# Transformer block with attention, bidirectional state-space mixing and routed experts

A Trainium2 kernel in Tile, and a series of changes to it. Each change is traced through the code, then its result is given.

The kernel projects 512 tokens through `w_in` and runs a bidirectional state-space branch and an eight-head attention. It then mixes both through gates and output projections and sends the result to sixteen routed experts. Weights and activations are split into `hi` and `lo` parts, and `mm3` sums three matmuls per product in PSUM, whose eight 2 KiB banks per partition, as the PSUM page of the Trainium skill gives them, are shared by the tags `mm`, `sc`, `tp` and `ac` as 2, 3, 2 and 1. The projection of the x, z and gate columns is a generator, `stream`, that emits one `mm3` per unit; `fill` interleaves these units with the other phases, and each unit is followed by a `tick()` that issues the work queued with `defer` that is then due. Since dependencies are derived from the order in which the code emits reads and writes, the tick arithmetic decides whether a write stands ahead of its reader and how many slots of a tag are held at once.

## The inputs

The reference program's inputs, by name, type and shape:

~~~text
x: float32 [1, 512, 1024]
norm_mix_w: float32 [1, 1024]
w_in: float32 [1, 1024, 4112]
b_gate: float32 [1, 2048]
q_norm_w: float32 [1, 64]
k_norm_w: float32 [1, 64]
w_attn_o: float32 [1, 512, 1024]
conv_w: float32 [1, 7, 768]
conv_b: float32 [1, 768]
dt_bias: float32 [1, 2, 8]
a_log: float32 [1, 2, 8]
d_skip: float32 [1, 8]
ssd_norm_w: float32 [1, 512]
w_ssd_o: float32 [1, 512, 1024]
w_out: float32 [1, 1024, 1024]
norm_ffn_w: float32 [1, 1024]
w_router_group: float32 [1, 1024, 4]
b_router_group: float32 [1, 4]
w_router_expert: float32 [1, 1024, 16]
b_router_expert: float32 [1, 16]
w1: float32 [1, 16, 1024, 512]
w3: float32 [1, 16, 1024, 512]
w2: float32 [1, 16, 512, 1024]
~~~

## The kernel

This version passes the check below. Parts that the changes do not touch are left out, as marked.

~~~python
import math
from contextlib import ExitStack
import numpy as np
import concourse.bass as bass
import concourse.tile as tile
from concourse import mybir
from concourse._compat import with_exitstack
F32 = mybir.dt.float32
F32R = mybir.dt.float32r
BF16 = mybir.dt.bfloat16
I32 = mybir.dt.int32
AF = mybir.ActivationFunctionType
ALU = mybir.AluOpType
AX = mybir.AxisListType
PSUM = bass.MemoryType.PSUM
P = 128
S = 512
D = 1024
NT = S // P
KD = D // P
NH = 8
HD = 64
NE = 16
DE = 512
EPS = 1e-6
C_ID, C_TF, C_TB, C_TS, C_IO = 0, 128, 256, 384, 512
C_TOK = 640
C_TC = 644
C_COS = 652
C_SIN = C_COS + 256
C_N = C_SIN + 256
NB_RAW, NB_WHL = 3, 2
NA8, NA4, NA2 = 4, 8, 9
NE4, NE4B, NE4C = 16, 8, 1
NG, AHEAD = 3,2
HP = 100000
SK = (1, 2, 3, 4, 5, 6, 2)
SB = 3
ORD = "z0 z1 x4 x5 z2 x0 x1 z3 x2 x3"
P_A = (10, 3, 3, 2, 2, 2, 4, 2)
SPL = 2
F_C = 4
F_D = 4
F_E = 1.5
PSB = {"mm": 2, "sc": 3, "tp": 2, "ac": 1}
CAP, OVF = 96, 104
R_CW, R_CB, R_BG, R_SN, R_NF, R_N = 32, 74, 80, 96, 100, 108
def constants():
    c = np.zeros((P, C_N), np.float32)
    p = np.arange(P)
    c[:, C_ID:C_ID + P] = np.eye(P)
    c[:, C_TF:C_TF + P] = p[:, None] <= p[None, :]
    c[:, C_TB:C_TB + P] = p[:, None] >= p[None, :]
    c[:, C_TS:C_TS + P] = p[:, None] < p[None, :]
    c[:, C_IO:C_IO + P] = p[None, :]
    for t in range(NT):
        c[:, C_TOK + t] = t * P + p
        c[:, C_TC + 2 * t] = p
        c[:, C_TC + 2 * t + 1] = t * P
    tok = np.arange(S)
    half = HD // 2
    inv = (np.float32(10000.0) ** (-np.arange(0, half, 2, dtype=np.float32) / np.float32(half))).astype(np.float32)
    ang_r = (tok // 64).astype(np.float32)[:, None] * inv[None, :]
    ang_c = (tok % 64).astype(np.float32)[:, None] * inv[None, :]
    cos = np.concatenate([np.cos(ang_r)] * 2 + [np.cos(ang_c)] * 2, axis=1)
    sin = np.concatenate([-np.sin(ang_r), np.sin(ang_r), -np.sin(ang_c), np.sin(ang_c)], axis=1)
# ... lines 67 to 70 left out
def tile_block(ctx: ExitStack, tc: tile.TileContext, x, norm_mix_w, w_in, b_gate, q_norm_w, k_norm_w,
# ... lines 72 to 75 left out
    V, A, T, G = nc.vector, nc.scalar, nc.tensor, nc.gpsimd
    x, out = x[0], out[0]
    ctx.enter_context(tc.manual_schedule(engines={nc.sync.engine}))
    cp = ctx.enter_context(tc.tile_pool(name="cp", bufs=1))
    tiny = ctx.enter_context(tc.tile_pool(name="tiny", bufs=2))
    rawp = ctx.enter_context(tc.tile_pool(name="rawp", bufs=NB_RAW))
    whl = ctx.enter_context(tc.tile_pool(name="whl", bufs=NB_WHL))
    psp = ctx.enter_context(tc.tile_pool(name="psp", bufs=2, space=PSUM))
# ... lines 84 to 86 left out
    def bank(tag, nm):
        return psp.tile([P, 512], F32, tag=tag, name=nm, bufs=PSB[tag])
    def pool(name, side=None):
        st = ExitStack()
        p = st.enter_context(tc.tile_pool(name=name, bufs=1, side=side, reuse_waits="tile"))
        return p, st
    def alloc(pl_, tag, kb, bufs):
        def f(nm, dt=F32, pat=None, **kw):
            t_ = pl_.tile([P, kb * 256], dt, tag=tag, name=nm, bufs=bufs)
            return t_.rearrange(pat, **kw) if pat else t_
        return f
    def rsqrt(y, v, n, nm, tmp=None):
        if tmp is None:
            t = tiny.tile([P, n], I32, tag="rq_t%d" % n, name=nm + "_t")
            a = tiny.tile([P, n], F32, tag="rq_a%d" % n, name=nm + "_a")
        else:
            t, a = tmp
        V.tensor_scalar(t, v.bitcast(I32), 1, None, op0=ALU.logical_shift_right)
        V.tensor_scalar(y.bitcast(I32), t, -1, 0x5F3759DF, op0=ALU.mult, op1=ALU.add)
        for _ in range(3):
            V.tensor_tensor(a, y, y, op=ALU.mult)
            V.scalar_tensor_tensor(a, a, -0.5, v, op0=ALU.mult, op1=ALU.mult)
            V.scalar_tensor_tensor(y, a, 1.5, y, op0=ALU.add, op1=ALU.mult)
    def split(hi, lo, src):
        A.activation(hi, src, AF.Copy)
        V.tensor_tensor(lo, src, hi.bitcast(F32), op=ALU.subtract)
    wpools, wcount = [whl], [0]
    r4 = alloc(rawp, "raw", 4, NB_RAW)
    def hl_pair(nm):
        wp = wpools[wcount[0] % len(wpools)]
        wcount[0] += 1
        return [wp.tile([P, 1024], F32R, tag=x_, name=nm + "_" + x_) for x_ in ("hi", "lo")]
    def wsplit(raw, k, n, nm, after=None):
        hi, lo = [t_[:, :k * n].rearrange("p (k n) -> p k n", k=k) for t_ in hl_pair(nm)]
        if after:
            with tc.issue_after(after[0].ins):
                A.activation(hi, raw, AF.Copy)
            with tc.issue_after(after[1].ins):
                V.tensor_tensor(lo, raw, hi.bitcast(F32), op=ALU.subtract)
        else:
            with tc.high_priority(HP):
                split(hi, lo, raw)
        return hi, lo
    def piece(k, n, nm, parts):
        raw = rawp.tile([P, 1024], F32, tag="raw", name=nm + "_r")[:, :k * n].rearrange("p (k n) -> p k n", k=k)
        for (a, b, s) in parts:
            nc.sync.dma_start(raw[:, :, a:b], s)
        return wsplit(raw, k, n, nm)
    def mm3(ps, lh, ll, rh, rl, first, last):
        T.matmul(ps, lhsT=lh, rhs=rh, start=first, stop=False)
        T.matmul(ps, lhsT=lh, rhs=rl, start=False, stop=False)
        T.matmul(ps, lhsT=ll, rhs=rh, start=False, stop=last)
    gp, gp_x = pool("gp")
    g8 = alloc(gp, "g8", 8, 4)
    qp, qp_x = pool("qp")
    hp, hp_x = pool("hp", "right")
    h8 = alloc(hp, "h8", 8, 4)
    ap1, ap1_x = pool("ap1")
    a8 = alloc(ap1, "a8", 8, NA8)
    a4 = alloc(ap1, "a4", 4, NA4)
    def a2(nm, dt=F32, pat=None, **kw):
        t_ = ap1.tile([P, 520], dt, tag="a2", name=nm, bufs=NA2)[:, 0:512]
        return t_.rearrange(pat, **kw) if pat else t_
    b2, b4 = a2, a4
    xp2 = [a8("x%d" % i, F32, "p (t d) -> p t d", t=2) for i in range(2)]
    nx = a8("nx", F32, "p (t d) -> p t d", t=2)
# ... lines 153 to 156 left out
    def load_x(t):
        xt = xp2[t // 2][:, t % 2, :]
        nc.sync.dma_start(xt, x[t * P:(t + 1) * P, :])
        xts.append(xt)
    KV_K = (0, 3, 6, 8)
    load_x(0)
    load_x(1)
    for k0, k1 in zip(KV_K[:-1], KV_K[1:]):
        raw = r4("kv_r%d" % k0)[:, :(k1 - k0) * 272].rearrange("p (k n) -> p k n", n=272)
        nc.sync.dma_start(raw[:, :, 0:256], w_in_v[:, k0:k1, 512:768])
        nc.sync.dma_start(raw[:, :, 256:272], w_in_v[:, k0:k1, 2048:2064])
        kvraw.append(raw)
    nc.scalar.dma_start(nmw, norm_mix_w[0].partition_broadcast(P))
    cst = cp.tile([P, C_COS], F32, name="cst")
# ... lines 171 to 175 left out
    identr = cp.tile([P, P], F32R, name="identr")
    ones = cp.tile([P, P], F32, name="ones")
    G.memset(ones, 1.0)
    rows = cp.tile([P, P], F32, name="rows")
    G.memset(rows, 0.0)
    pc = cp.tile([P, R_N], F32, name="pc")
    prm = cp.tile([P, 180], F32, name="prm")
    for a, b, s in ((0, 16, dt_bias), (16, 32, a_log), (32, 96, q_norm_w), (96, 160, k_norm_w),
                    (160, 164, b_router_group), (164, 180, b_router_expert)):
        s = s[0] if len(s.shape) == 2 else s[0].rearrange("a b -> (a b)")
        G.dma_start(prm[:, a:b], s.partition_broadcast(P))
    wr = cp.tile([P, KD, 20], F32, name="wr")
# ... lines 188 to 192 left out
    qkr = [qp.tile([P, 640], F32, tag="qk", name="qk%d" % t, bufs=4) for t in range(NT)]
    v_s = qp.tile([P, NT, 2, P], F32R, tag="v_s", name="v_s")
    dtr = cp.tile([P, NT, 16], F32, name="dtr")
    kvw, qw = [], []
    def tok_weights():
        for k0, k1, raw in zip(KV_K[:-1], KV_K[1:], kvraw):
            n = (k1 - k0) * 272
            pair = hl_pair("kv%d" % k0) if k1 < KD else [kvl[:, 0:n], kvl[:, n:2 * n]]
            pair = [t_[:, :n].rearrange("p (k n) -> p k n", n=272) for t_ in pair]
            split(pair[0], pair[1], raw)
            kvw.extend([(pair[0][:, k, :], pair[1][:, k, :]) for k in range(k1 - k0)])
        qw[:] = [[g8("qw%s%d" % (x_, i), F32R, "p (k n) -> p k n", k=4) for x_ in "hl"] for i in range(2)]
        for k0 in range(0, KD, 2):
            raw = r4("q_r%d" % k0, F32, "p (k n) -> p k n", k=2)
            nc.sync.dma_start(raw, w_in_v[:, k0:k0 + 2, 0:512])
            if k0 in (2, 6):
                load_x(2 if k0 == 2 else 3)
            kk = k0 % 4
            split(qw[k0 // 4][0][:, kk:kk + 2, :], qw[k0 // 4][1][:, kk:kk + 2, :], raw)
# ... lines 212 to 227 left out
    ss1 = cp.tile([P, NT], F32, name="ss1")
    rs1 = cp.tile([P, NT], F32, name="rs1")
# ... lines 230 to 242 left out
    ssq = cp.tile([P, NT, 10], F32, name="ssq")
    rsq = cp.tile([P, NT, 10], F32, name="rsq")
# ... lines 245 to 264 left out
    with tc.issue_after(v_h.ins):
        tok_weights()
        wsw = cp.tile([P, 2, HD], F32, name="wsw")
# ... lines 268 to 293 left out
    dsk = cp.tile([4, 2], F32, name="dsk")
# ... lines 295 to 300 left out
    V.tensor_copy(rows[0:4, :].rearrange("p (h q) -> p h q", h=2), dsk.unsqueeze(2).to_broadcast([4, 2, 64]))
    pst = bank("tp", "pst")
    T.transpose(pst[:, :P], rows, ident)
    after_h = ExitStack()
# ... lines 305 to 307 left out
    rc = cp.tile([P, NT, NE, 5], BF16, name="rc")
    V.tensor_copy(rc[:, :, :, 0:2],
                  cst[:, C_TC:C_TC + 8].rearrange("p (t j) -> p t j", j=2).unsqueeze(2).to_broadcast([P, NT, NE, 2]))
    tkd = cp.tile([P, NT], F32, name="tkd")
    V.tensor_scalar(tkd, cst[:, C_TOK:C_TOK + NT], float(1 - S), None, op0=ALU.add)
    onb = cp.tile([P, P], BF16, name="onb")
    tsb = cp.tile([P, P], BF16, name="tsb")
# ... lines 315 to 317 left out
    aexp = cp.tile([P, 16], F32, name="aexp")
# ... lines 319 to 323 left out
    BC = a4("BC", F32, "p (k s) -> p k s", k=2)
    x_tok = a8("x_tok", F32, K4, k=4)
    B_tok = a2("B_tok", F32, "p (c n) -> p c n", c=NT)
    Cd = a4("Cd", F32, "p (g s) -> p g s", g=2)
    zs = g8("zs", F32, K4, k=4)
    gat = []
    def xc(m):
        return xT[:, m, :] if m < 4 else BC[:, m - 4, :]
    later, clock = [], [0.0, 0]
    def defer(n, f):
        later.append((clock[1] + n, f))
    def ev_x(m, bk):
        u_ = ap1.tile([P, 520], F32, tag="a2", name="up%d" % m, bufs=NA2)
        def head():
            V.memset(u_[:, 0:3], 0.0)
            V.memset(u_[:, S + 3:S + 6], 0.0)
            A.activation(u_[:, 3:S + 3], bk, AF.Copy)
            A.activation(xc(m), u_[:, 0:S], AF.Identity,
                         scale=pc[:, R_CW + m:R_CW + m + 1], bias=pc[:, R_CB + m:R_CB + m + 1])
        def taps(q0, q1):
            for q in range(q0, q1):
                i = R_CW + q * 6 + m
                V.scalar_tensor_tensor(xc(m), u_[:, q:q + S], pc[:, i:i + 1], xc(m), op0=ALU.mult, op1=ALU.add)
        defer(1, head)
        defer(3, lambda: taps(1, 4))
        defer(6, lambda: taps(4, 7))
        defer(10, lambda: A.activation(xc(m), xc(m), AF.Silu))
        def tok():
            pt = bank("tp", "pxt%d" % m)
            for c in range(NT):
                T.transpose(pt[:, c * P:(c + 1) * P], xc(m)[:, c * P:(c + 1) * P], ident)
            dst = B_tok if m == 4 else x_tok[:, :, m * P:(m + 1) * P]
            defer(1, lambda: A.activation(dst, pt.rearrange("p (c n) -> p c n", c=NT), AF.Copy))
        def cd():
            for g in range(2):
                for hf in range(2):
                    A.activation(Cd[hf * 64:(hf + 1) * 64, g, :], BC[g * 64:(g + 1) * 64, 1, :], AF.Copy)
        defer(12, cd if m == 5 else tok)
    def ev_z(m, bk):
        defer(1, lambda: A.activation(zs[:, m, :], bk, AF.Silu))
    def ev_g(m, bk):
        if m % 4 == 0:
            gat.append(g8("gat%d" % (m // 4), F32, K4, k=4))
        g_ = gat[m // 4]
        defer(1, lambda: A.activation(g_[:, m % 4, :], bk, AF.Identity, bias=pc[:, R_BG + m:R_BG + m + 1]))
    chunks = [(c_[0], int(c_[1:])) for c_ in ORD.split()]
    chunks += [("g", m) for m in range(16) if ("g", m) not in chunks]
    base = {"x": (1280, ev_x), "z": (768, ev_z), "g": (2064, ev_g)}
    craw, csplit = {}, {}
    def chunk_load(i):
        if i < len(chunks):
            kind, m = chunks[i]
            c0 = base[kind][0] + m * P
            craw[i] = r4("wc_r%d" % i, F32, "p (k n) -> p k n", k=KD)
            nc.sync.dma_start(craw[i], w_in_v[:, :, c0:c0 + P])
    def chunk_split(i):
        if i < len(chunks):
            hi, lo = [t_.rearrange("p (k n) -> p k n", k=KD) for t_ in hl_pair("wc%d" % i)]
            raw = craw.pop(i)
            csplit[i] = hi, lo
            A.activation(hi, raw, AF.Copy)
            defer(1, lambda: V.tensor_tensor(lo, raw, hi.bitcast(F32), op=ALU.subtract))
            defer(1, lambda: chunk_load(i + NB_RAW))
    def stream():
        for i, (kind, m) in enumerate(chunks):
            wh, wl = csplit.pop(i)
            bk = bank("mm", "%s_b%d" % (kind, m))
            for k in range(KD):
                mm3(bk, wh[:, k, :], wl[:, k, :], hTh[k // 4][:, k % 4, :], hTl[k // 4][:, k % 4, :],
                    k == 0, k == KD - 1)
                if k == SPL:
                    chunk_split(i + 1)
                if k == KD - 1:
                    base[kind][1](m, bk)
                yield
    units = stream()
    def tick():
        clock[1] += 1
        for r_ in sorted([r_ for r_ in later if r_[0] <= clock[1]], key=lambda r_: r_[0]):
            later.remove(r_)
            r_[1]()
    def fill(n):
        clock[0] += n
        while clock[0] >= 1:
            clock[0] -= 1
            next(units, None)
            tick()
    for i in range(NB_RAW):
        chunk_load(i)
    chunk_split(0)
    tick()
    fill(P_A[0])
    def pair_split(dst, src):
        A.activation(dst[:, :, 0, :], src, AF.Copy)
        V.tensor_tensor(dst[:, :, 1, :], src, dst[:, :, 0, :].bitcast(F32), op=ALU.subtract)
    def head_t(tiles, j, nm):
        pt = psp.tile([P, 512], F32R, tag="tp", name=nm)
        for t in range(NT):
            T.transpose(pt[:, t * P:(t + 1) * P], tiles[t][:, j, :, :].rearrange("p a d -> p (a d)"), identr)
        return pt.bitcast(F32)
    def t64(nm, f=NT * 16):
        return cp.tile([P, f], F32, name=nm)
    dt, da, An, wend, etot = [t64(n).rearrange("p (c d h) -> p c d h", c=NT, d=2)
                              for n in ("dt", "da", "An", "wend", "etot")]
    def fl(ap):
        return ap.rearrange("p c d h -> p (c d h)")
    dr2 = dtr.rearrange("p c d -> p (c d)")
    sf = a2("sf")
    u, r, s_, z_, pl = [sf[:, i * 64:(i + 1) * 64] for i in range(5)]
    V.scalar_tensor_tensor(u, dr2, -1.0, dr2, op0=ALU.mult, op1=ALU.min)
    A.activation(u, u, AF.Exp)
    fill(P_A[1])
    V.tensor_scalar(r, u, 2.0, None, op0=ALU.add)
    V.reciprocal(r, r)
    V.tensor_tensor(s_, u, r, op=ALU.mult)
    V.tensor_tensor(z_, s_, s_, op=ALU.mult)
    V.tensor_scalar(pl, z_, 1.0 / 17, None, op0=ALU.mult)
    for n in (15, 13, 11, 9, 7, 5, 3):
        V.scalar_tensor_tensor(pl, pl, 1.0 / n, z_, op0=ALU.add, op1=ALU.mult)
    V.scalar_tensor_tensor(pl, pl, 1.0, s_, op0=ALU.add, op1=ALU.mult)
    V.tensor_scalar(u, dr2, 0.0, None, op0=ALU.max)
    V.scalar_tensor_tensor(fl(dt), pl, 2.0, u, op0=ALU.mult, op1=ALU.add)
    V.scalar_tensor_tensor(da.rearrange("p c d h -> p c (d h)"), dt.rearrange("p c d h -> p c (d h)"), -1.0,
                           aexp.unsqueeze(1).to_broadcast([P, NT, 16]), op0=ALU.mult, op1=ALU.mult)
    fill(P_A[2])
    pa = bank("sc", "pa")
    T.matmul(pa[:, 0:32], lhsT=trif, rhs=da[:, :, 0, :], start=True, stop=True)
    T.matmul(pa[:, 32:64], lhsT=trib, rhs=da[:, :, 1, :], start=True, stop=True)
    T.matmul(pa[:, 64:128], lhsT=ones, rhs=fl(da), start=True, stop=True)
    fill(P_A[3])
    for d in range(2):
        V.tensor_copy(An[:, :, d, :], pa[:, d * 32:(d + 1) * 32].rearrange("p (c h) -> p c h", h=8))
    V.tensor_tensor(fl(wend), pa[:, 64:128], fl(An), op=ALU.subtract)
    A.activation(fl(etot), pa[:, 64:128], AF.Exp)
    A.activation(wend, wend, AF.Exp)
    fill(P_A[4])
    V.tensor_tensor(wend, wend, dt, op=ALU.mult)
    pat = bank("sc", "pat")
    T.transpose(pat[:64, :P], fl(An), ident)
    fill(P_A[5])
    at_s = cp.tile([64, P], F32, name="at_s")
    V.tensor_copy(at_s, pat[:64, :P])
    G.dma_start(at_d, at_s)
    ksh = b4("ksh", F32R, "p (g s) -> p g s", g=2)
    ksl = b4("ksl", F32R, "p (g s) -> p g s", g=2)
    kd = []
    for t in range(NT):
        k_ = b2("kd%d" % t, F32R, "p (g j a d) -> p g j a d", g=2, j=2, a=2)
        src = qkr[t][:, 512:640].rearrange("p (g d) -> p g d", g=2)
        for a_ in range(2):
            A.activation(k_[:, :, 0, a_, :], src, AF.Copy)
        for a_ in range(2):
            V.tensor_tensor(k_[:, :, 1, a_, :], src, k_[:, :, 0, 0, :].bitcast(F32), op=ALU.subtract)
        kd.append(k_.rearrange("p g j a d -> p (g j) a d"))
        fill(P_A[6])
    for g in range(2):
        for j_, dst in enumerate((ksh, ksl)):
            ph = head_t(kd, 2 * g + j_, "pk%d_%d" % (g, j_))
            fill(P_A[7])
            A.activation(dst[:, g, :], ph, AF.Copy)
    fill(8 * max(i for i, c_ in enumerate(chunks) if c_[0] == "x") + 22 - clock[1])
    St = a8("St", F32, K4, k=4)
    Sa = a8("Sa", F32, K4, k=4)
    xws = {}
    def state_in(c):
        xw = a4("xw%d" % c, F32, "p (d h q) -> p d h q", d=2, h=8)
        for d in range(2):
            V.tensor_tensor(xw[:, d], x_tok[:, c, :].rearrange("p (h q) -> p h q", q=64),
                            wend[:, c, d, :].unsqueeze(2).to_broadcast([P, 8, 64]), op=ALU.mult)
        xws[c] = xw
    def state(c):
        xw = xws.pop(c)
        for g in range(2):
            st = bank("sc", "st%d_%d" % (c, g))
            for d in range(2):
                T.matmul(st[d * 64:(d + 1) * 64, :256], lhsT=B_tok[:, c, g * 64:(g + 1) * 64],
                         rhs=xw[:, d, g * 4:g * 4 + 4, :].rearrange("p h q -> p (h q)"), start=True, stop=True)
            A.activation(St[:, c, g * 256:(g + 1) * 256], st[:, :256], AF.Copy)
    def carry(i):
        d, cur = i
        nxt = cur + 1 - 2 * d
        sl = slice(d * 64, d * 64 + 64)
        if cur == (0, 3)[d]:
            V.memset(Sa[sl, cur, :], 0.0)
            V.tensor_copy(Sa[sl, nxt, :], St[sl, cur, :])
        else:
            V.tensor_tensor(Sa[sl, nxt, :].rearrange("p (h q) -> p h q", q=64),
                            Sa[sl, cur, :].rearrange("p (h q) -> p h q", q=64),
                            etot[sl, cur, d, :].unsqueeze(2).to_broadcast([64, 8, 64]), op=ALU.mult)
            V.tensor_tensor(Sa[sl, nxt, :], Sa[sl, nxt, :], St[sl, cur, :], op=ALU.add)
    yT = g8("yT", F32, K4, k=4)
    ssd, pys = {}, {}
    def parts(u):
        c, g = divmod(u, 2)
        return c, g, "%d_%d" % (c, g), slice(c * P, (c + 1) * P)
# ... lines 519 to 531 left out
    def ssd_decay(u):
        c, g, un, cs = parts(u)
        gs_ = slice(g * 64, (g + 1) * 64)
        Ab, E2 = ssd[u]
        pcb = bank("sc", "pcb" + un)
        T.matmul(pcb[:, :P], lhsT=BC[gs_, 0, cs], rhs=BC[gs_, 1, cs], start=True, stop=True)
        seg = a4("seg" + un, F32, "p (d h i) -> p d h i", d=2, h=4)
# ... lines 539 to 545 left out
    def ssd_mix(u):
        c, g, un, cs = parts(u)
        pcb, seg, E2 = ssd[u]
        cbm = tiny.tile([P, 2, P], F32, tag="cbm", name="cbm" + un)
        V.tensor_tensor(cbm[:, 0, :], pcb[:, :P], trif, op=ALU.mult)
        V.tensor_tensor(cbm[:, 1, :], pcb[:, :P], trib, op=ALU.mult)
        for d in range(2):
            for hh in range(4):
                V.scalar_tensor_tensor(seg[:, d, hh, :], seg[:, d, hh, :],
                                       dt[:, c, d, g * 4 + hh:g * 4 + hh + 1], cbm[:, d, :],
                                       op0=ALU.mult, op1=ALU.mult)
        M = a2("M" + un, F32, "p (h i) -> p h i", h=4)
        V.tensor_tensor(M, seg[:, 0], seg[:, 1], op=ALU.add)
        V.tensor_tensor(E2, E2, Cd[:, g, cs].unsqueeze(1).to_broadcast([P, 4, P]), op=ALU.mult)
        ssd[u] = M, E2
    def ssd_out(u):
        c, g, un, cs = parts(u)
        if g == 0:
            pys[c] = bank("ac", "py%d" % c)
        py = pys[c]
        M, E2 = ssd.pop(u)
        for hh in range(4):
            h = g * 4 + hh
            o = py[(h % 2) * 64:(h % 2) * 64 + 64, (h // 2) * P:(h // 2 + 1) * P]
            T.matmul(o, lhsT=x_tok[:, c, h * 64:(h + 1) * 64], rhs=M[:, hh, :], start=True, stop=False)
            T.matmul(o, lhsT=Sa[:, c, h * 64:(h + 1) * 64], rhs=E2[:, hh, :], start=False, stop=True)
        if g == 1:
            defer(1, lambda: y_out(c))
    ps_ = bank("sc", "pssq")
    def y_out(c):
        cs = slice(c * P, (c + 1) * P)
        for m in range(4):
            V.scalar_tensor_tensor(yT[:, m, cs], xT[:, m, cs], pc[:, m:m + 1], pys[c][:, m * P:(m + 1) * P],
                                   op0=ALU.mult, op1=ALU.add)
        V.tensor_tensor(yT[:, :, cs], yT[:, :, cs], zs[:, :, cs], op=ALU.mult)
        defer(2, lambda: A.activation(zs[:, :, cs], yT[:, :, cs], AF.Square))
        defer(4, lambda: y_ss(c))
    def y_ss(t):
        for m in range(4):
            T.matmul(ps_[:, 2 * t:2 * t + 2], lhsT=zs[:, m, t * P:(t + 1) * P], rhs=ones[:, 0:2],
                     start=(m == 0), stop=(m == 3))
    def run(steps, n):
        for i in sorted(steps):
            for _, f, a in sorted(steps[i], key=lambda r_: r_[0]):
                f(a)
            fill(n(i))
    steps = {}
    def at(i, o, f, a):
        steps.setdefault(i, []).append((o, f, a))
# ... lines 595 to 599 left out
    for u in range(2 * NT):
        at(SB + u - 1, 4, ssd_load, u)
        at(SB + u, 6, ssd_decay, u)
        at(SB + u + 1, 5, ssd_mix, u)
        at(SB + u + 2, 2, ssd_out, u)
    run(steps, lambda i: F_C if i < SB else F_D)
    vy = cp.tile([P, NT], F32, name="vy")
    ry = cp.tile([P, NT], F32, name="ry")
    attT_h = a8("attT_h", F32R, K4, k=4)
    attT_l = a8("attT_l", F32R, K4, k=4)
    ssdT_h = a8("ssdT_h", F32R, K4, k=4)
    ssdT_l = a8("ssdT_l", F32R, K4, k=4)
    def y_norm():
        V.tensor_scalar(vy, ps_[:, 0:2 * NT].rearrange("p (t j) -> p t j", j=2)[:, :, 0], 1.0 / 512, EPS,
                        op0=ALU.mult, op1=ALU.add)
        rsqrt(ry, vy, NT, "rsy")
        defer(2, y_rr)
    def y_rr():
        rr = bank("sc", "prr")
        for t in range(NT):
            T.matmul(rr[:, t * P:(t + 1) * P], lhsT=ry[:, t:t + 1].to_broadcast([P, P]), rhs=ident,
                     start=True, stop=True)
        for m in range(4):
            defer(1 + 2 * m, lambda m=m: y_scale(m, rr))
    def y_scale(m, rr):
        V.tensor_tensor(yT[:, m, :], yT[:, m, :], rr, op=ALU.mult)
        sw = pc[:, R_SN + m:R_SN + m + 1]
        A.activation(ssdT_h[:, m, :], yT[:, m, :], AF.Copy, scale=sw)
        V.scalar_tensor_tensor(ssdT_l[:, m, :], yT[:, m, :], sw, ssdT_h[:, m, :].bitcast(F32),
                               op0=ALU.mult, op1=ALU.subtract)
    defer(7, y_norm)
    ar, qss, qd = None, {}, None
    def q_heads(h):
        nonlocal qd
        if h % 4 == 0:
            qd = []
            for i in range(2):
                q2_ = b4("qd%d_%d" % (h, i), F32R, "p (t h a d) -> p t h a d", t=2, h=4, a=2)
                for t in range(2):
                    pair_split(q2_[:, t], qkr[2 * i + t][:, h * HD:(h + 4) * HD].rearrange("p (h d) -> p h d", d=HD))
                    qd.append(q2_[:, t])
        qss[h] = b2("qs%d" % h, F32R)
        A.activation(qss[h], head_t(qd, h % 4, "pqt%d" % h), AF.Copy)
    prs, pts, pos, ars = {}, {}, {}, {}
    scs, sms = {}, {}
    def scores(u):
        h, qt = divmod(u, NT)
        kv = h // 4
        sc = scs[u] = bank("sc", "sc%d" % u)
        ql = qss[h][:, qt * P:(qt + 1) * P]
        T.matmul(sc, lhsT=ql, rhs=ksh[:, kv, :], start=True, stop=False)
        T.matmul(sc, lhsT=ql, rhs=ksl[:, kv, :], start=False, stop=True)
    def softmax(u):
        sc = scs.pop(u)
        nm = tiny.tile([P, 1], F32, tag="nm", name="nm%d" % u, bufs=4)
        V.tensor_reduce(nm, sc, axis=AX.X, op=ALU.max, negate=True)
        pr_ = prs[u] = b2("pr%d" % u)
        sm = sms[u] = tiny.tile([P, 1], F32, tag="sm", name="sm%d" % u, bufs=4)
        A.activation(pr_, sc, AF.Exp, bias=nm, accum_out=sm)
    def normalize(u):
        sm, pr_ = sms.pop(u), prs[u]
        V.reciprocal(sm, sm)
        V.tensor_scalar(pr_, pr_, sm, None, op0=ALU.mult)
    def probs_t(u):
        pr_ = prs.pop(u)
        pt = scs[u] = bank("tp", "ppt%d" % u)
        for kt in range(NT):
            T.transpose(pt[:, kt * P:(kt + 1) * P], pr_[:, kt * P:(kt + 1) * P], ident)
    def probs_split(u):
        if u % 2 == 0:
            pts[u // 2] = [b4("PT%s%d" % (x_, u // 2), F32R, "p (k q) -> p k q", k=NT) for x_ in "hl"]
        PTh, PTl = pts[u // 2]
        q2 = slice((u % 2) * P, (u % 2 + 1) * P)
        split(PTh[:, :, q2], PTl[:, :, q2], scs.pop(u).rearrange("p (k q) -> p k q", k=NT))
    def values(j):
        h, qh = divmod(j, 2)
        if qh == 0:
            pos[h] = bank("ac", "po%d" % h)
        PTh, PTl = pts.pop(j)
        o = pos[h][:, qh * 256:(qh + 1) * 256]
        for kt in range(NT):
            T.matmul(o, lhsT=v_s[:, kt, h // 4, :], rhs=PTh[:, kt, :], start=(kt == 0), stop=False)
            T.matmul(o, lhsT=v_s[:, kt, h // 4, :], rhs=PTl[:, kt, :], start=False, stop=(kt == NT - 1))
    def head_out(h):
        hb = (h % 2) * 64
        if h % 2 == 0:
            ars[0] = b2("ar%d" % h)
        ar = ars[0]
        tm = b2("tm%d" % h)[0:64, :]
        po = pos.pop(h)
        A.activation(tm, po[64:128, :], AF.Copy)
        V.tensor_tensor(ar[hb:hb + 64, :], po[0:64, :], tm, op=ALU.add)
        if h % 2 == 1:
            split(attT_h[:, h // 2, :], attT_l[:, h // 2, :], ar)
    steps = {}
    for u in range(NH * NT):
        at(u, 3, scores, u)
        at(u + SK[0], 6, softmax, u)
        at(u + SK[1], 4, normalize, u)
        at(u + SK[2], 2, probs_t, u)
        at(u + SK[3], 5, probs_split, u)
    for h in range(NH):
        at(h * NT - SK[6], 7, q_heads, h)
        for qh in range(2):
            at(h * NT + 2 * qh + 1 + SK[4], 1, values, 2 * h + qh)
        at(h * NT + 3 + SK[5], 0, head_out, h)
    run(steps, lambda i: F_E)
    fill(1000)
    for i in range(4):
        A.activation(gat[i], gat[i], AF.Sigmoid)
    order.close()
    hp_x.close()
    mp, mp_x = pool("mp", "right")
    m8 = alloc(mp, "m8", 8, 4)
    mTh = [m8("mTh%d" % i, F32R, K4, k=4) for i in range(2)]
    mTl = [m8("mTl%d" % i, F32R, K4, k=4) for i in range(2)]
    wa_v = w_attn_o[0].rearrange("(k p) f -> p k f", p=P)
    wo_v = w_ssd_o[0].rearrange("(k p) f -> p k f", p=P)
    for b in range(4):
        for j in range(2):
            m = 2 * b + j
            raw = r4("wm_r%d" % m, F32, "p (k n) -> p k n", k=KD)
            nc.sync.dma_start(raw[:, 0:4, :], wa_v[:, :, m * P:(m + 1) * P])
            nc.sync.dma_start(raw[:, 4:8, :], wo_v[:, :, m * P:(m + 1) * P])
            wh, wl = wsplit(raw, KD, P, "wm%d" % m)
            pA = bank("mm", "pA%d" % m)
            for k in range(4):
                mm3(pA, wh[:, k, :], wl[:, k, :], attT_h[:, k, :], attT_l[:, k, :], k == 0, k == 3)
            pS = bank("mm", "pS%d" % m)
            for k in range(4):
                mm3(pS, wh[:, 4 + k, :], wl[:, 4 + k, :], ssdT_h[:, k, :], ssdT_l[:, k, :], k == 0, k == 3)
            ga, gs = gat[m // 4][:, m % 4, :], gat[2 + m // 4][:, m % 4, :]
            V.tensor_tensor(ga, ga, pA, op=ALU.mult)
            V.tensor_tensor(gs, gs, pS, op=ALU.mult)
            V.tensor_tensor(ga, ga, gs, op=ALU.add)
            split(mTh[m // 4][:, m % 4, :], mTl[m // 4][:, m % 4, :], ga)
    ap1_x.close()
    qp_x.close()
    gp_x.close()
    ep = ctx.enter_context(tc.tile_pool(name="ep", bufs=1, reuse_waits="tile"))
    e4 = alloc(ep, "e4", 4, NE4)
    whl2 = ctx.enter_context(tc.tile_pool(name="whl2", bufs=2, reuse_waits="tile"))
    wpools.append(whl2)
    lp, lp_x = pool("lp")
    l4 = alloc(lp, "l4", 4, 5)
    l2 = alloc(lp, "l2", 2, 4)
    wr_h = cp.tile([P, KD, 20], F32R, name="wr_h")
    wr_l = cp.tile([P, KD, 20], F32R, name="wr_l")
    V.tensor_tensor(wr, wr, pc[:, R_NF:R_NF + KD].unsqueeze(2).to_broadcast([P, KD, 20]), op=ALU.mult)
    split(wr_h, wr_l, wr)
    mk = cp.tile([P, NT, NE], BF16, name="mk")
    cw = cp.tile([P, NT, NE], F32, name="cw")
    x2h = [lp.tile([P, 2, D], F32, tag="x2", name="x2_%d" % i, bufs=2) for i in range(2)]
# ... lines 753 to 758 left out
    def wout_piece(nh, kq):
        return piece(2, 512, "wt%d_%d" % (nh, kq), [(0, 512, wv[:, kq * 2:kq * 2 + 2, nh * 512:(nh + 1) * 512])])
    def wout_mm(bk, t, kq, w):
        for k in range(2):
            kk = kq * 2 + k
            ts_ = slice(t * P, (t + 1) * P)
            mm3(bk, mTh[kk // 4][:, kk % 4, ts_], mTl[kk // 4][:, kk % 4, ts_], w[0][:, k, :], w[1][:, k, :],
                kk == 0, kk == KD - 1)
    def x2_add(t, nh, bk):
        ns = slice(nh * 512, (nh + 1) * 512)
        xs = x2h[t // 2][:, t % 2, ns]
        V.tensor_tensor(xs, xs, bk, op=ALU.add)
        sqj = lp.tile([P, 512], F32, tag="sqj", name="sqj%d_%d" % (t, nh))
        A.activation(sqj, xs, AF.Square, accum_out=ssh[:, t, nh:nh + 1])
# ... lines 773 to 786 left out
    def logits_t(t):
        lgT = lp.tile([20, P], F32, tag="lgT", name="lgT%d" % t)
        V.tensor_copy(lgT, lgb[t][:20, :P])
        T.transpose(plt_[:, t * 20:(t + 1) * 20], lgT, ident[:20, :20])
    plt_ = bank("ac", "plt")
    ssh = cp.tile([P, NT, 2], F32, name="ssh")
    ss2 = cp.tile([P, NT], F32, name="ss2")
    rs2 = cp.tile([P, NT], F32, name="rs2")
    def h2_out(t0, t1):
        tp_ = slice(t0, t1)
        V.reduce_sum(ss2[:, tp_], ssh[:, tp_, :], axis=AX.X)
        V.tensor_scalar(ss2[:, tp_], ss2[:, tp_], 1.0 / D, EPS, op0=ALU.mult, op1=ALU.add)
        rsqrt(rs2[:, tp_], ss2[:, tp_], t1 - t0, "rs2_%d" % t0)
        for t in range(t0, t1):
            V.scalar_tensor_tensor(us[t], x2h[t // 2][:, t % 2, :], rs2[:, t:t + 1], nfw, op0=ALU.mult, op1=ALU.mult)
            G.dma_start(h2_d[t * P:(t + 1) * P, :], us[t])
    def rt(nm, shape, dt_=F32):
        return lp.tile([P] + shape, dt_, tag="r_" + nm, name="r_" + nm)
    lg = rt("lg", [NT, 20])
    def lg_t(t):
        V.scalar_tensor_tensor(lg[:, t, :], plt_[:, t * 20:(t + 1) * 20], rs2[:, t:t + 1], prm[:, 160:180],
                               op0=ALU.mult, op1=ALU.add)
# ... lines 809 to 836 left out
    def b4_(a):
        return a.unsqueeze(2).to_broadcast([P, n5, 4])
# ... lines 839 to 869 left out
    slot = cp.tile([P, NT, NE], F32, name="slot")
    V.scalar_tensor_tensor(slot, mk, -1.0, tkd.unsqueeze(2).to_broadcast([P, NT, NE]), op0=ALU.add, op1=ALU.mult)
    V.tensor_tensor(slot, slot, pp[:, 0:NT * NE].rearrange("p (t e) -> p t e", t=NT), op=ALU.add)
    oh0 = lp.tile([P, NT, CAP], F32, tag="oh0", name="oh0")
# ... lines 874 to 901 left out
    cnt = cp.tile([P, NE], F32, name="cnt")
# ... lines 903 to 908 left out
    def hilo(tag, bufs, k, nm, n):
        t_ = xp.tile([P, k, OVF], F32R, tag=tag, name=nm, bufs=bufs)
        return t_[:, :, :n]
    def slots(sl, rhs_cols, nm, n):
        pi = bank("tp", "pi" + nm)
        oh = xp.tile([P, NT, OVF], BF16, tag="oh", name="oh" + nm, bufs=2)
# ... lines 915 to 919 left out
        ix = tiny.tile([P, 1], I32, tag="ix", name="ix" + nm, bufs=6)
        V.tensor_scalar(ix[:n], pi[:n, 0:1], pi[:n, 1:2], None, op0=ALU.add)
        ti = tiny.tile([P, 1], F32, tag="ti", name="ti" + nm, bufs=6)
        V.reduce_sum(ti[:n], pi[:n, 2:5], axis=AX.X)
        return ix, ti[:n]
    def stage0(sl, rhs_cols, nm, n=CAP):
        with tc.high_priority(2 * HP):
            ix, c = slots(sl, rhs_cols, nm, n)
        if nm == "e0":
            return ix, c, None
        g = gb("g" + nm)
        G.indirect_dma_start(g[:n], None, h2_d, bass.IndirectOffsetOnAxis(ap=ix[:n, 0:1], axis=0))
        return ix, c, g
# ... lines 933 to 936 left out
    def epiece(src, k, n, nm, after=None):
        raw = raws[ecount[0]](nm + "_r", F32, "p (k n) -> p k n", k=k)
        ecount[0] += 1
        nc.sync.dma_start(raw, src)
        return wsplit(raw, k, n, nm, after)
    def tokens_in(st, nm, n=CAP):
        ix, c, g = st
        hh_ = hilo("hh", 4, KD, "hh" + nm, n)
        hl_ = hilo("hh", 4, KD, "hl" + nm, n)
        with tc.high_priority(2 * HP):
            for kb in range(2):
                pt = bank("tp", "pg%s_%d" % (nm, kb))
                for j in range(4):
                    T.transpose(pt[:, j * P:j * P + n], g[:n, (kb * 4 + j) * P:(kb * 4 + j + 1) * P], ident[:n, :n])
                split(hh_[:, kb * 4:kb * 4 + 4, :], hl_[:, kb * 4:kb * 4 + 4, :],
                      pt.rearrange("p (k s) -> p k s", k=4)[:, :, :n])
        return ix, c, hh_, hl_
    def up(st, w, nm, n=CAP, after=None):
        ix, c, hh_, hl_ = st
        p_ = bank("mm", "p" + nm)
        for q in range(4):
            wh, wl = epiece(w[:, q * 2:q * 2 + 2, :], 2, 512, "%s_%d" % (nm, q), after)
            for k in range(2):
                kk = q * 2 + k
                mm3(p_[:n], hh_[:, kk, :], hl_[:, kk, :], wh[:, k, :], wl[:, k, :], kk == 0, kk == KD - 1)
        return p_
    def gate(st, pu, pv, nm, n=CAP):
        sl = b2("sl" + nm)
        with tc.high_priority(2 * HP):
            A.activation(sl[:n], pu[:n], AF.Silu)
            V.tensor_tensor(sl[:n], sl[:n], pv[:n], op=ALU.mult)
        return st[0], st[1], sl
    def gated(st, nm, n=CAP):
        ix, c, sl = st
        gh = hilo("gh", 4, 4, "gh" + nm, n)
        gl = hilo("gh", 4, 4, "gl" + nm, n)
        with tc.high_priority(2 * HP):
            pt = bank("tp", "pq" + nm)
            for j in range(4):
                T.transpose(pt[:, j * P:j * P + n], sl[:n, j * P:(j + 1) * P], ident[:n, :n])
            split(gh, gl, pt.rearrange("p (k s) -> p k s", k=4)[:, :, :n])
        return ix, c, gh, gl
# ... lines 979 to 994 left out
    def do0(e):
        return stage0(slot[:, :, e], lambda t: rc[:, t, e, :], "e%d" % e)
# ... lines 997 to 1013 left out
    nxi = cp.tile([P, NE + 1], I32, name="nxi")
    nxf = cp.tile([P, NE + 1], F32, name="nxf")
# ... lines 1016 to 1020 left out
    tab = cp.tile([P, NE, 2 * NT], F32, name="tab")
# ... lines 1022 to 1024 left out
    cur = cp.tile([P, 2 * NT], F32, name="cur")
    rcx = cp.tile([P, NT, 5], BF16, name="rcx")
    dfx = cp.tile([P, NT], F32, name="dfx")
# ... lines 1028 to 1050 left out
_INS = ["x", "norm_mix_w", "w_in", "b_gate", "q_norm_w", "k_norm_w", "w_attn_o", "conv_w", "conv_b",
        "dt_bias", "a_log", "d_skip", "ssd_norm_w", "w_ssd_o", "w_out", "norm_ffn_w",
        "w_router_group", "b_router_group", "w_router_expert", "b_router_expert", "w1", "w3", "w2"]
def kernel(**inputs):
# ... lines 1055 to 1060 left out
    for name, a in vals.items():
        arrays["in_%s_dram" % name] = a
        args.append(nc.dram_tensor("in_%s_dram" % name, a.shape, mybir.dt.from_np(a.dtype), kind="ExternalInput").ap())
    args.append(nc.dram_tensor("out_0_dram", (1, S, D), F32, kind="ExternalOutput").ap())
# ... lines 1065 to 1069 left out
~~~

## The check

Each version is built for the chip and then run in the instruction-level simulator with its race detector on. The run must end, and the outputs must be finite and agree with the reference within bounds. A version can fail by a data race (a PSUM bank conflict among them), a semaphore race, a deadlock, NaN or inf, wrong values, a read of memory that it has not written, or a refusal by the build. The simulator fills memory that was never written with NaN and refuses most reads of bytes that still belong to an earlier tile. Tile gives a tile its slot at its first write; tiles of one tag take their slots in the order in which the code first writes them, while other ready work may be reordered; a deadlock over slots is found when the kernel is built.

## Change 1, to the kernel above

~~~diff
--- before.py
+++ after.py
@@ -34,10 +34,11 @@
 NE4, NE4B, NE4C = 16, 8, 1
 NG, AHEAD = 3,2
 HP = 100000
-SK = (1, 2, 3, 4, 5, 6, 2)
-SB = 3
+SK = (1, 2, 4, 5, 7, 8, 3)
+LOD = 2
+SB = 4
 ORD = "z0 z1 x4 x5 z2 x0 x1 z3 x2 x3"
-P_A = (10, 3, 3, 2, 2, 2, 4, 2)
+P_A = (4, 4, 12, 3, 2, 2, 3, 2)
 SPL = 2
 F_C = 4
 F_D = 4
@@ -358,7 +359,7 @@
             for g in range(2):
                 for hf in range(2):
                     A.activation(Cd[hf * 64:(hf + 1) * 64, g, :], BC[g * 64:(g + 1) * 64, 1, :], AF.Copy)
-        defer(12, cd if m == 5 else tok)
+        defer(14, cd if m == 5 else tok)
     def ev_z(m, bk):
         defer(1, lambda: A.activation(zs[:, m, :], bk, AF.Silu))
     def ev_g(m, bk):
@@ -382,8 +383,8 @@
             raw = craw.pop(i)
             csplit[i] = hi, lo
             A.activation(hi, raw, AF.Copy)
-            defer(1, lambda: V.tensor_tensor(lo, raw, hi.bitcast(F32), op=ALU.subtract))
-            defer(1, lambda: chunk_load(i + NB_RAW))
+            defer(LOD, lambda: V.tensor_tensor(lo, raw, hi.bitcast(F32), op=ALU.subtract))
+            defer(LOD, lambda: chunk_load(i + NB_RAW))
     def stream():
         for i, (kind, m) in enumerate(chunks):
             wh, wl = csplit.pop(i)
@@ -411,13 +412,14 @@
     for i in range(NB_RAW):
         chunk_load(i)
     chunk_split(0)
-    tick()
+    for _ in range(LOD):
+        tick()
     fill(P_A[0])
     def pair_split(dst, src):
         A.activation(dst[:, :, 0, :], src, AF.Copy)
         V.tensor_tensor(dst[:, :, 1, :], src, dst[:, :, 0, :].bitcast(F32), op=ALU.subtract)
     def head_t(tiles, j, nm):
-        pt = psp.tile([P, 512], F32R, tag="tp", name=nm)
+        pt = psp.tile([P, 512], F32R, tag="mm", name=nm, bufs=PSB["mm"])
         for t in range(NT):
             T.transpose(pt[:, t * P:(t + 1) * P], tiles[t][:, j, :, :].rearrange("p a d -> p (a d)"), identr)
         return pt.bitcast(F32)
@@ -460,7 +462,7 @@
     V.tensor_tensor(wend, wend, dt, op=ALU.mult)
     pat = bank("sc", "pat")
     T.transpose(pat[:64, :P], fl(An), ident)
-    fill(P_A[5])
+    fill(1)
     at_s = cp.tile([64, P], F32, name="at_s")
     V.tensor_copy(at_s, pat[:64, :P])
     G.dma_start(at_d, at_s)
@@ -475,13 +477,13 @@
         for a_ in range(2):
             V.tensor_tensor(k_[:, :, 1, a_, :], src, k_[:, :, 0, 0, :].bitcast(F32), op=ALU.subtract)
         kd.append(k_.rearrange("p g j a d -> p (g j) a d"))
-        fill(P_A[6])
+        fill(2)
     for g in range(2):
         for j_, dst in enumerate((ksh, ksl)):
             ph = head_t(kd, 2 * g + j_, "pk%d_%d" % (g, j_))
             fill(P_A[7])
             A.activation(dst[:, g, :], ph, AF.Copy)
-    fill(8 * max(i for i, c_ in enumerate(chunks) if c_[0] == "x") + 22 - clock[1])
+    fill(8 * max(i for i, c_ in enumerate(chunks) if c_[0] == "x") + 24 - clock[1])
     St = a8("St", F32, K4, k=4)
     Sa = a8("Sa", F32, K4, k=4)
     xws = {}
@@ -561,7 +563,7 @@
     def ssd_out(u):
         c, g, un, cs = parts(u)
         if g == 0:
-            pys[c] = bank("ac", "py%d" % c)
+            pys[c] = bank("tp", "py%d" % c)
         py = pys[c]
         M, E2 = ssd.pop(u)
         for hh in range(4):
@@ -684,13 +686,18 @@
         hb = (h % 2) * 64
         if h % 2 == 0:
             ars[0] = b2("ar%d" % h)
-        ar = ars[0]
+        ar, po = ars[0], pos.pop(h)
         tm = b2("tm%d" % h)[0:64, :]
-        po = pos.pop(h)
         A.activation(tm, po[64:128, :], AF.Copy)
-        V.tensor_tensor(ar[hb:hb + 64, :], po[0:64, :], tm, op=ALU.add)
-        if h % 2 == 1:
-            split(attT_h[:, h // 2, :], attT_l[:, h // 2, :], ar)
+        def out_add():
+            V.tensor_tensor(ar[hb:hb + 64, :], po[0:64, :], tm, op=ALU.add)
+            if h % 2 == 1:
+                defer(2, out_split)
+        def out_split():
+            A.activation(attT_h[:, h // 2, :], ar, AF.Copy)
+            defer(2, lambda: V.tensor_tensor(attT_l[:, h // 2, :], ar, attT_h[:, h // 2, :].bitcast(F32),
+                                             op=ALU.subtract))
+        defer(1, out_add)
     steps = {}
     for u in range(NH * NT):
         at(u, 3, scores, u)
~~~

The change defers the `lo` split by `LOD` ticks, lengthens several lags, moves `head_t` to tag `mm` and `py` to `tp`, and defers the steps of `head_out`. Two things are to be checked: whether the two `mm` banks serve `head_t` and the `stream` accumulators without a circular wait, and whether the `a2` and `a4` slots cover every tile held under the new `SK`.

`stream` fills one `mm` bank in 8 units. The last unit calls `ev_x`, `ev_z` or `ev_g`, whose `defer(1, ...)` read is issued by the `tick()` before the next chunk's first `mm3`. `head_t` holds one `mm` tile until its copy, two units later in the `ksh` loop and at once in `q_heads`. At each of their first writes at most one other `mm` tile has accesses to come, so two banks close no circle.

In attention `a2` holds three `pr` tiles (`softmax` at `u + 1`, `probs_t` at `u + 4`), two `qs`, one `ar` and one `tm`: 7 of `NA2` = 9. The last read of `ar` comes five ticks after the odd `head_out`, by the fill of the third step after it; the next `ar` starts four steps on. `a4` holds `ksh`, `ksl` and two `qd`. Pair j of `PT` is written at step 2j + 5 and read at 2j + 8, so two pairs add 4: exactly `NA4` = 8.

Two opening ticks issue chunk 0's `lo` before the first unit. The last copy into `x_tok` falls at 81 + 14 + 1 = 96, the clock that the fill reaches, so `py` meets no `tok` tile in `tp`, and `y_out` reads each `py` one tick after its second `ssd_out`.

Verdict: it passes the check.

Result: the version passed the check.

## Change 2, on top of change 1

~~~diff
--- before.py
+++ after.py
@@ -412,8 +412,7 @@
     for i in range(NB_RAW):
         chunk_load(i)
     chunk_split(0)
-    for _ in range(LOD):
-        tick()
+    tick()
     fill(P_A[0])
     def pair_split(dst, src):
         A.activation(dst[:, :, 0, :], src, AF.Copy)
@@ -462,7 +461,7 @@
     V.tensor_tensor(wend, wend, dt, op=ALU.mult)
     pat = bank("sc", "pat")
     T.transpose(pat[:64, :P], fl(An), ident)
-    fill(1)
+    fill(P_A[5])
     at_s = cp.tile([64, P], F32, name="at_s")
     V.tensor_copy(at_s, pat[:64, :P])
     G.dma_start(at_d, at_s)
@@ -477,7 +476,7 @@
         for a_ in range(2):
             V.tensor_tensor(k_[:, :, 1, a_, :], src, k_[:, :, 0, 0, :].bitcast(F32), op=ALU.subtract)
         kd.append(k_.rearrange("p g j a d -> p (g j) a d"))
-        fill(2)
+        fill(P_A[6])
     for g in range(2):
         for j_, dst in enumerate((ksh, ksl)):
             ph = head_t(kd, 2 * g + j_, "pk%d_%d" % (g, j_))
~~~

The change replaces the loop of `LOD` ticks after `chunk_split(0)` with a single `tick()` and takes two later fills from `P_A`. Two things are to be checked: whether the first chunk's `lo` is written before the first `mm3` of `stream` reads it, and whether the `a2` slots cover the `kd` tiles and the `up` tiles that the changed fills interleave.

`chunk_split(0)` runs at clock 0. It writes `hi` at once, but the subtraction into `lo` is under `defer(LOD, ...)` with `LOD` = 2, so it is due at clock 2. The single `tick()` brings the clock to 1 and issues nothing. `fill(P_A[0])` calls `next(units, None)` before its own `tick()`, so the first unit runs at clock 1. Its `mm3` ends in a matmul with `lhsT=ll`, which is `wl[:, k, :]` of chunk 0. The subtraction is emitted only by the tick after that unit. The read stands ahead of the tile's only write, and the bytes in the two-slot `lo` tag are those that `tok_weights` left for a `kv` pair.

The four `kd` tiles are held until the last `head_t` of the `ksh` loop. An `up` tile lives from `defer(1, head)` to the taps at `defer(6, ...)`, and x chunks end at least 8 units apart, so one is held. `B_tok` adds one and `sf` is already dead: 6 of `NA2` = 9.

The slots suffice; the first unit multiplies stale weights, on a chip as well.

Verdict: it reads memory that it has not written, or goes out of bounds.

Result: the version read memory that it had not written, or went out of bounds.

~~~text
RuntimeError: Attempt to read data for sbuf tensor wc0_lo_663 (id: 90) accessed memory that's potentially conflicting with
  - kv0_lo_168 (line 119, id: 37)
~~~

## Change 3, on top of change 1

~~~diff
--- before.py
+++ after.py
@@ -367,8 +367,8 @@
             gat.append(g8("gat%d" % (m // 4), F32, K4, k=4))
         g_ = gat[m // 4]
         defer(1, lambda: A.activation(g_[:, m % 4, :], bk, AF.Identity, bias=pc[:, R_BG + m:R_BG + m + 1]))
-    chunks = [(c_[0], int(c_[1:])) for c_ in ORD.split()]
-    chunks += [("g", m) for m in range(16) if ("g", m) not in chunks]
+    chunks = [("x", 4), ("x", 5), ("z", 0), ("x", 0), ("z", 1), ("x", 1), ("z", 2), ("x", 2), ("z", 3), ("x", 3)]
+    chunks += [("g", m) for m in range(16)]
     base = {"x": (1280, ev_x), "z": (768, ev_z), "g": (2064, ev_g)}
     craw, csplit = {}, {}
     def chunk_load(i):
@@ -383,8 +383,8 @@
             raw = craw.pop(i)
             csplit[i] = hi, lo
             A.activation(hi, raw, AF.Copy)
-            defer(LOD, lambda: V.tensor_tensor(lo, raw, hi.bitcast(F32), op=ALU.subtract))
-            defer(LOD, lambda: chunk_load(i + NB_RAW))
+            defer(1, lambda: V.tensor_tensor(lo, raw, hi.bitcast(F32), op=ALU.subtract))
+            defer(1, lambda: chunk_load(i + NB_RAW))
     def stream():
         for i, (kind, m) in enumerate(chunks):
             wh, wl = csplit.pop(i)
@@ -412,9 +412,8 @@
     for i in range(NB_RAW):
         chunk_load(i)
     chunk_split(0)
-    for _ in range(LOD):
-        tick()
-    fill(P_A[0])
+    tick()
+    fill(2)
     def pair_split(dst, src):
         A.activation(dst[:, :, 0, :], src, AF.Copy)
         V.tensor_tensor(dst[:, :, 1, :], src, dst[:, :, 0, :].bitcast(F32), op=ALU.subtract)
@@ -462,7 +461,7 @@
     V.tensor_tensor(wend, wend, dt, op=ALU.mult)
     pat = bank("sc", "pat")
     T.transpose(pat[:64, :P], fl(An), ident)
-    fill(1)
+    fill(P_A[5])
     at_s = cp.tile([64, P], F32, name="at_s")
     V.tensor_copy(at_s, pat[:64, :P])
     G.dma_start(at_d, at_s)
@@ -477,7 +476,7 @@
         for a_ in range(2):
             V.tensor_tensor(k_[:, :, 1, a_, :], src, k_[:, :, 0, 0, :].bitcast(F32), op=ALU.subtract)
         kd.append(k_.rearrange("p g j a d -> p (g j) a d"))
-        fill(2)
+        fill(P_A[6])
     for g in range(2):
         for j_, dst in enumerate((ksh, ksl)):
             ph = head_t(kd, 2 * g + j_, "pk%d_%d" % (g, j_))
~~~

The change hardcodes a chunk order starting with `x4`, defers the `lo` split by one tick after a single opening `tick()`, and alters three fills. Two things are to be checked: whether the last x chunk's copy into `x_tok` is issued before `state_in` reads it, and whether `zs` has had its last read by `y_ss` when `gat2` needs its `g8` slot.

After one opening `tick()`, unit n runs at clock n. `x3` is chunk 9, so its last unit is 80 and `ev_x` queues `tok` for 80 + 14 = 94. `tok` queues its copy into `x_tok` for 95. The fill runs to 8 * 9 + 24 = 96, so that copy is emitted before `run` starts and before any `state_in`. With `defer(1, ...)`, chunk 0's `lo` is also emitted by the opening tick, ahead of unit 1.

The `g8` tag has 4 slots; after the four `qw` tiles they are first written in the order `zs`, `gat0`, `gat1`, `yT`, and `gat2` is the next. With steps counted from 0, `ssd_out(7)` stands at step `SB + u + 2` = 13, after thirteen fills of 4, at clock 148. `y_out(3)` follows at 149, the `Square` at 151 and `y_ss(3)` at 153. `gat2` belongs to chunk 18, whose last unit, 152, queues its write for 153 too. `tick()` sorts by due time alone and the sort is stable: `y_ss(3)`, queued at 149, goes before the write queued at 152. The last read of `zs` is emitted first, and its slot frees without needing `gat2`.

Verdict: it passes the check.

Result: the version passed the check.

## Change 4, to the kernel above

~~~diff
--- before.py
+++ after.py
@@ -34,10 +34,10 @@
 NE4, NE4B, NE4C = 16, 8, 1
 NG, AHEAD = 3,2
 HP = 100000
-SK = (1, 2, 3, 4, 5, 6, 2)
-SB = 3
+SK = (1, 2, 3, 4, 6, 7, 3)
+SB = 4
 ORD = "z0 z1 x4 x5 z2 x0 x1 z3 x2 x3"
-P_A = (10, 3, 3, 2, 2, 2, 4, 2)
+P_A = (4, 4, 12, 3, 2, 2, 3, 2)
 SPL = 2
 F_C = 4
 F_D = 4
@@ -358,7 +358,7 @@
             for g in range(2):
                 for hf in range(2):
                     A.activation(Cd[hf * 64:(hf + 1) * 64, g, :], BC[g * 64:(g + 1) * 64, 1, :], AF.Copy)
-        defer(12, cd if m == 5 else tok)
+        defer(14, cd if m == 5 else tok)
     def ev_z(m, bk):
         defer(1, lambda: A.activation(zs[:, m, :], bk, AF.Silu))
     def ev_g(m, bk):
@@ -417,7 +417,7 @@
         A.activation(dst[:, :, 0, :], src, AF.Copy)
         V.tensor_tensor(dst[:, :, 1, :], src, dst[:, :, 0, :].bitcast(F32), op=ALU.subtract)
     def head_t(tiles, j, nm):
-        pt = psp.tile([P, 512], F32R, tag="tp", name=nm)
+        pt = psp.tile([P, 512], F32R, tag="sc", name=nm, bufs=PSB["sc"])
         for t in range(NT):
             T.transpose(pt[:, t * P:(t + 1) * P], tiles[t][:, j, :, :].rearrange("p a d -> p (a d)"), identr)
         return pt.bitcast(F32)
@@ -561,7 +561,7 @@
     def ssd_out(u):
         c, g, un, cs = parts(u)
         if g == 0:
-            pys[c] = bank("ac", "py%d" % c)
+            pys[c] = bank("tp", "py%d" % c)
         py = pys[c]
         M, E2 = ssd.pop(u)
         for hh in range(4):
~~~

The change moves `head_t` to tag `sc` and `py` to `tp`, raises `SB` and some `SK` lags, resets `P_A`, and defers `tok` and `cd` by 14. Two things are to be checked: whether the fill ending in `+ 22` issues the last copy into `x_tok` before `state_in` reads it, and whether three `sc` banks cover `head_t`, `scores`, `pssq` and `prr`.

One opening `tick()` makes unit n run at clock n. `x3` is chunk 9, its last unit is 80, and `ev_x` now queues `tok` for 80 + 14 = 94. `tok` emits its transposes there and queues the copy into `x_tok` for 95. The fill still aims at 8 * 9 + 22 = 94, so it ends with that copy pending. `run` calls a step's functions before its `fill`, so no tick intervenes. The state work opens with `state_in`, because `state` pops from `xws`, which `state_in` fills, and `carry` reads `St`, which `state` writes. `state_in` multiplies all 512 columns of `x_tok[:, c, :]`, while columns 384 to 511, the `m` = 3 block, have no write ahead of it. Those bytes hold whatever the `a8` slot held before, and a chip would scale that data.

In the `ksh` loop `head_t` holds one `sc` bank. In attention two `scores` tiles plus `pssq` or `prr` make three; `prr` starts two ticks after the last read of `pssq`. `q_heads` runs after `softmax` has freed one bank. Three banks suffice, and the break is at `x_tok`.

Verdict: it reads memory that it has not written, or goes out of bounds.

Result: the version read memory that it had not written, or went out of bounds.

~~~text
RuntimeError: Attempt to read data for sbuf tensor x_tok_652 (id: 82) accessed memory that's potentially conflicting with
  - nx_91 (line 95, id: 8)
~~~

## Change 5, on top of change 3

~~~diff
--- before.py
+++ after.py
@@ -37,12 +37,13 @@
 SK = (1, 2, 4, 5, 7, 8, 3)
 LOD = 2
 SB = 4
-ORD = "z0 z1 x4 x5 z2 x0 x1 z3 x2 x3"
+ORD = "z0 z1 x4 x5 x0 z2 x1 x2 x3 z3"
 P_A = (4, 4, 12, 3, 2, 2, 3, 2)
 SPL = 2
+NG8 = 4
 F_C = 4
 F_D = 4
-F_E = 1.5
+F_E = 2.0
 PSB = {"mm": 2, "sc": 3, "tp": 2, "ac": 1}
 CAP, OVF = 96, 104
 R_CW, R_CB, R_BG, R_SN, R_NF, R_N = 32, 74, 80, 96, 100, 108
@@ -138,7 +139,7 @@
         T.matmul(ps, lhsT=lh, rhs=rl, start=False, stop=False)
         T.matmul(ps, lhsT=ll, rhs=rh, start=False, stop=last)
     gp, gp_x = pool("gp")
-    g8 = alloc(gp, "g8", 8, 4)
+    g8 = alloc(gp, "g8", 8, NG8)
     qp, qp_x = pool("qp")
     hp, hp_x = pool("hp", "right")
     h8 = alloc(hp, "h8", 8, 4)
@@ -367,8 +368,8 @@
             gat.append(g8("gat%d" % (m // 4), F32, K4, k=4))
         g_ = gat[m // 4]
         defer(1, lambda: A.activation(g_[:, m % 4, :], bk, AF.Identity, bias=pc[:, R_BG + m:R_BG + m + 1]))
-    chunks = [("x", 4), ("x", 5), ("z", 0), ("x", 0), ("z", 1), ("x", 1), ("z", 2), ("x", 2), ("z", 3), ("x", 3)]
-    chunks += [("g", m) for m in range(16)]
+    chunks = [(c_[0], int(c_[1:])) for c_ in ORD.split()]
+    chunks += [("g", m) for m in range(16) if ("g", m) not in chunks]
     base = {"x": (1280, ev_x), "z": (768, ev_z), "g": (2064, ev_g)}
     craw, csplit = {}, {}
     def chunk_load(i):
@@ -383,8 +384,8 @@
             raw = craw.pop(i)
             csplit[i] = hi, lo
             A.activation(hi, raw, AF.Copy)
-            defer(1, lambda: V.tensor_tensor(lo, raw, hi.bitcast(F32), op=ALU.subtract))
-            defer(1, lambda: chunk_load(i + NB_RAW))
+            defer(LOD, lambda: V.tensor_tensor(lo, raw, hi.bitcast(F32), op=ALU.subtract))
+            defer(LOD, lambda: chunk_load(i + NB_RAW))
     def stream():
         for i, (kind, m) in enumerate(chunks):
             wh, wl = csplit.pop(i)
@@ -418,7 +419,7 @@
         A.activation(dst[:, :, 0, :], src, AF.Copy)
         V.tensor_tensor(dst[:, :, 1, :], src, dst[:, :, 0, :].bitcast(F32), op=ALU.subtract)
     def head_t(tiles, j, nm):
-        pt = psp.tile([P, 512], F32R, tag="mm", name=nm, bufs=PSB["mm"])
+        pt = psp.tile([P, 512], F32R, tag="tp", name=nm)
         for t in range(NT):
             T.transpose(pt[:, t * P:(t + 1) * P], tiles[t][:, j, :, :].rearrange("p a d -> p (a d)"), identr)
         return pt.bitcast(F32)
@@ -433,7 +434,7 @@
     u, r, s_, z_, pl = [sf[:, i * 64:(i + 1) * 64] for i in range(5)]
     V.scalar_tensor_tensor(u, dr2, -1.0, dr2, op0=ALU.mult, op1=ALU.min)
     A.activation(u, u, AF.Exp)
-    fill(P_A[1])
+    fill(2)
     V.tensor_scalar(r, u, 2.0, None, op0=ALU.add)
     V.reciprocal(r, r)
     V.tensor_tensor(s_, u, r, op=ALU.mult)
@@ -696,7 +697,7 @@
             A.activation(attT_h[:, h // 2, :], ar, AF.Copy)
             defer(2, lambda: V.tensor_tensor(attT_l[:, h // 2, :], ar, attT_h[:, h // 2, :].bitcast(F32),
                                              op=ALU.subtract))
-        defer(1, out_add)
+        defer(0, out_add)
     steps = {}
     for u in range(NH * NT):
         at(u, 3, scores, u)
~~~

The change restores `ORD` with a new order, defers the `lo` split by `LOD`, returns `head_t` to `tp`, raises `F_E`, and alters one fill and the `out_add` delay. Two things are to be checked: whether the single `tick()` gets the first chunk's `lo` written before `mm3` reads it, and whether two `tp` banks cover `head_t`, `tok`, `py` and `probs_t`.

`chunk_split(0)` emits the copy into `hi` at clock 0 and queues the subtraction into `lo` with `defer(LOD, ...)`, due at clock 2. One `tick()` follows and stops at clock 1. `fill(2)` then calls `next(units, None)` before its first `tick()`, so `mm3` for `k` = 0 is emitted at clock 1, and its third matmul reads `lo` through `lhsT=ll`. The subtraction comes one tick after that matmul. Nothing has written the tile ahead of the read; the `lo` slot holds what a `kv` pair of `tok_weights` left there, and a chip would multiply by those stale weights.

`tp` has two banks. In the `ksh` loop one `head_t` tile can meet one `tok` tile, which is copied a tick later. The last `tok` copy falls at 72 + 14 + 1 = 87, before the fill ends at 88, so `py` meets no `tok`; each `py` is read by `y_out` before the next is written. In attention `probs_t(u)` joins tile u - 1, which `probs_split` frees before `q_heads` calls `head_t`. Two banks cover these, but the first unit has already read an unwritten `lo`.

Verdict: it reads memory that it has not written, or goes out of bounds.

Result: the version read memory that it had not written, or went out of bounds.

~~~text
RuntimeError: Attempt to read data for sbuf tensor wc0_lo_663 (id: 90) accessed memory that's potentially conflicting with
  - kv0_lo_168 (line 120, id: 37)
~~~
